# A change to a kernel

A Trainium2 kernel in raw Bass. Each change is traced through the code before it is run; then its result is given, and at the end why.

## The inputs

From the reference program:

~~~python
D_MODEL = 1024
BATCH = 1
SEQ = 2048
DEPTH = 1
DEC_BATCH = 8
DEC_SEQ = 1
PAST_LEN = 1024
PAGE_SIZE = 128
DN_HEADS = 4
DN_DK = 128
DN_DV = 128
CONV_W = 4
CHUNK = 64
AT_HEADS = 8
AT_HD = 64
DIL_PAIRS = ((128, 1), (512, 4), (2048, 16))
WIN_MAX = max(w for w, _ in DIL_PAIRS)
BAND_BLK = 128
NUM_BUCKETS = 32
MAX_DIST = 2048
FFN_HIDDEN = -(-8 * D_MODEL // (3 * 256)) * 256
PLE_DIM = 256
RMS_EPS = 1e-6
DN_QK = DN_HEADS * DN_DK
DN_V = DN_HEADS * DN_DV
CONV_CH = 2 * DN_QK + DN_V
AT_W = AT_HEADS * AT_HD
MIX_W = DN_V + AT_W
IN_SPLITS = (CONV_CH, CONV_CH + DN_V, CONV_CH + DN_V + DN_HEADS, CONV_CH + DN_V + 2 * DN_HEADS,
             CONV_CH + DN_V + 2 * DN_HEADS + AT_W, CONV_CH + DN_V + 2 * DN_HEADS + 2 * AT_W)
IN_COLS = CONV_CH + DN_V + 2 * DN_HEADS + 3 * AT_W
kernel_name = 'hybrid_gated_delta_dilated_swa_step'
~~~

The reference program's inputs, by name, type and shape:

~~~text
x_prompt: float32 [1, 2048, 1024]
x_sample: float32 [8, 1, 1024]
cache_conv: float32 [1, 8, 3, 1536]
state_delta: float32 [1, 8, 4, 128, 128]
cache_win_k: float32 [1, 8, 1024, 8, 64]
cache_win_v: float32 [1, 8, 1024, 8, 64]
p_prompt: float32 [1, 1, 2048, 256]
p_sample: float32 [1, 8, 1, 256]
rel_bias: float32 [32, 8]
g_pre_mix: float32 [1, 1024]
w_in: float32 [1, 1024, 3592]
conv_w: float32 [1, 4, 1536]
a_log: float32 [1, 4]
dt_bias: float32 [1, 4]
g_dn_out: float32 [1, 128]
w_out: float32 [1, 1024, 1024]
g_post_mix: float32 [1, 1024]
g_pre_ffn: float32 [1, 1024]
w_gate_up: float32 [1, 1024, 5632]
w_down: float32 [1, 2816, 1024]
g_post_ffn: float32 [1, 1024]
w_ple_proj: float32 [1, 256, 1024]
w_ple_gate: float32 [1, 1024, 1024]
g_ple: float32 [1, 1024]
~~~

## The kernel

This version passes the check below. Parts that the changes do not touch are left out, as marked.

~~~python
from contextlib import ExitStack
import numpy as np
import concourse.bass as bass
from concourse import mybir
F32 = mybir.dt.float32
F32R = mybir.dt.float32r
ALU = mybir.AluOpType
ACT = mybir.ActivationFunctionType
AX_X = mybir.AxisListType.X
P = 128
D = 1024
S = 2048
NSAMP = 8
TB = 412
NB = 5
TOK = NB * TB
KD = D // P
HEADS, DK = 4, 128
AH, HD = 8, 64
FF = 2816
KF = FF // P
PLE = 256
KP = PLE // P
EPS = 1e-6
BIG = 1e30
DILS = (1, 4, 16)
UROW = AH * HD + 2 * AH
PAST = 1024
def allocators(nc, ctx):
    semaphores = []
    def sbuf(name, shape, dtype):
        return ctx.enter_context(nc.sbuf_tensor(name, shape, dtype))
    def psum(name, shape, dtype):
        return ctx.enter_context(nc.psum_tensor(name, shape, dtype))
    def sem(name):
        semaphores.append(nc.alloc_semaphore(name))
        return semaphores[-1]
    def clear():
        nc.clear_and_free_semaphores(semaphores)
        nc.all_engine_barrier()
    ctx.callback(clear)
    return sbuf, psum, sem
def landed(tile, par, per_tile=1):
    return (tile - par) * (8 * per_tile) + 16 * per_tile
def hi_lo_products(pe, out, w_hi, w_lo, a_hi, a_lo, first, last):
    pe.matmul(out, w_hi, a_hi, start=first, stop=False)
    pe.matmul(out, w_lo, a_hi, start=False, stop=False)
    return pe.matmul(out, w_hi, a_lo, start=False, stop=last)
N_DN, N_Z, N_AT = 12, 4, 12
NT = N_DN + N_Z + N_AT
ROW = 2088
SAMP0 = 3 + S
HALF = KD // 2
RING = 4
NU = 2 * NB
LATE_BANKS = (5, 6, 0, 1, 2)
MEAN_BANK = 7
def norm_and_input_projection(nc, t):
    with ExitStack() as ctx:
        sbuf, psum, sem = allocators(nc, ctx)
        h_hi = sbuf("pa_h_hi", [P, KD, TOK], F32R)
        h_lo = sbuf("pa_h_lo", [P, KD, TOK], F32R)
        work = sbuf("pa_work", [P, 2 * ROW + RING * HALF * TB], F32)
        w_raw = sbuf("pa_w", [P, 2, KD * P], F32)
        w_hi = sbuf("pa_whi", [P, 2, KD * P], F32R)
        w_lo = sbuf("pa_wlo", [P, 2, KD * P], F32R)
        rstd = sbuf("pa_rstd", [P, TOK], F32)
        gain = sbuf("pa_gain", [P, KD], F32)
        eps = sbuf("pa_eps", [P, 1], F32)
        ones_mean = sbuf("pa_ones", [P, P], F32)
        conv_w = sbuf("pa_convw", [P, N_DN * 4], F32)
        ps = psum("pa_proj", [P, 8, 512], F32)
        gain_loaded = sem("pa_gain_loaded")
        conv_w_loaded = sem("pa_conv_w_loaded")
        consts_set = sem("pa_consts_set")
        x_loaded = [sem(f"pa_x_loaded{r}") for r in range(RING)]
        squares_done = sem("pa_squares_done")
        adds_done = sem("pa_adds_done")
        halves_summed = sem("pa_halves_summed")
        roots_done = sem("pa_roots_done")
        rstd_done = sem("pa_rstd_done")
        h_hi_done = sem("pa_h_hi_done")
        h_lo_done = sem("pa_h_lo_done")
        zeros_set = sem("pa_zeros_set")
        w_loaded = [sem(f"pa_w_loaded{par}") for par in range(2)]
        w_hi_done = sem("pa_w_hi_done")
        w_lo_done = sem("pa_w_lo_done")
        proj_done = sem("pa_proj_done")
        evacuated = sem("pa_evacuated")
        gates_done = sem("pa_gates_done")
        taps_done = sem("pa_taps_done")
        conv_done = sem("pa_conv_done")
        silu_done = sem("pa_silu_done")
        perm4_done = sem("pa_perm4_done")
# ... lines 95 to 100 stand in the diff
        block = ctx.enter_context(nc.Block())
        raw = [work[:, i * ROW:(i + 1) * ROW] for i in range(2)]
        res = [work[:, (2 + i) * ROW:(3 + i) * ROW] for i in range(2)]
        r16 = work[:, 4 * ROW:5 * ROW]
        X0 = 2 * ROW
        HB_COLS = HALF * TB
        xh = [work[:, X0 + r * HB_COLS:X0 + (r + 1) * HB_COLS] for r in range(RING)]
        A0 = N_DN + N_Z
        CONV_COLS = SAMP0 + 4 * NSAMP - 3
        def samples(row, first, n):
            return row[:, SAMP0:SAMP0 + 4 * NSAMP].rearrange("p (b j) -> p b j", j=4)[:, :, first:first + n]
        def block_cols(b):
            return slice(b * TB, (b + 1) * TB)
        @block.sync
        def _(sp):
            def load_w(c, par):
                sp.dma_start(w_raw[:, par, :], t["w_in"][c]).then_inc(w_loaded[par], 16)
            def load_x(u):
                if u >= RING:
                    sp.wait_ge(halves_summed, u - RING + 1)
                k = u % 2 * HALF
                sp.dma_start(xh[u % RING].rearrange("p (k t) -> p k t", k=HALF),
                             t["xT"][u // 2][:, k:k + HALF, :]).then_inc(x_loaded[u % RING], 16)
            def load_ctx(c, par):
                sp.dma_start(samples(raw[par], 0, 3), t["cache_conv"][c]).then_inc(ctx_loaded[par], 16)
            sp.dma_start(gain[:, :], t["g_pre_mix"]).then_inc(gain_loaded, 16)
            load_x(0)
            load_w(0, 0)
            load_x(1)
            load_w(1, 1)
            load_x(2)
            load_x(3)
            sp.dma_start(conv_w[:, :], t["conv_w"]).then_inc(conv_w_loaded, 16)
            load_ctx(0, 0)
            load_ctx(1, 1)
            for u in range(RING, NU):
                load_x(u)
                if u == 5:
                    sp.wait_ge(w_lo_done, 1)
                    load_w(2, 0)
                if u == 6:
                    sp.wait_ge(w_lo_done, 2)
                    load_w(3, 1)
            def conv_tile(c, par, first, last):
# ... lines 145 to 158 stand in the diff
                conv_tile(2 * j, 0, False, False)
                conv_tile(2 * j + 1, 1, False, False)
            conv_tile(N_DN - 2, 0, False, True)
            conv_tile(N_DN - 1, 1, False, True)
            def gate_tile(c, par):
                sp.wait_ge(w_lo_done, c + 1)
                load_w(c + 2, par)
                sp.wait_ge(gates_done, c - (N_DN - 1))
                sp.dma_start(t["z"][c - N_DN], res[par][:, 0:TOK]).then_inc(z_stored[par], 16)
            for c in range(N_DN, A0):
                gate_tile(c, c % 2)
            def attn_tile(c, par, more):
                sp.wait_ge(w_lo_done, c + 1)
                if more:
                    load_w(c + 2, par)
                sp.wait_ge(evacuated, (c + 1) * NB)
                sp.dma_start(t["at"][c - A0], raw[par][:, 0:TOK]).then_inc(at_stored[par], 16)
                sp.wait_ge(perm4_done, c - (A0 - 1))
                sp.dma_start(t["at4"][c - A0], res[par][:, 0:S]).then_inc(at_stored[par], 16)
                sp.wait_ge(perm16_done, c - (A0 - 1))
                sp.dma_start(t["at16"][c - A0], r16[:, 0:S]).then_inc(at16_stored, 16)
            with sp.Fori(A0 // 2, (NT - 2) // 2) as j:
                attn_tile(2 * j, 0, True)
                attn_tile(2 * j + 1, 1, True)
            attn_tile(NT - 2, 0, True)
            attn_tile(NT - 1, 1, False)
# ... lines 185 to 191 stand in the diff
        @block.gpsimd
        def _(pool):
            pool.memset(ones_mean[:, :], 1.0 / D).then_inc(consts_set, 1)
            pool.memset(eps[:, :], EPS).then_inc(consts_set, 1)
            def split_lo(c, par):
                pool.wait_ge(w_hi_done, c + 1)
                pool.tensor_tensor(w_lo[:, par, :], w_raw[:, par, :], w_hi[:, par, :].bitcast(F32),
                                   ALU.subtract).then_inc(w_lo_done, 1)
            def add_squares(u):
                pool.wait_ge(squares_done, u + 1)
                x = xh[u % RING]
                pool.tensor_tensor(x[:, 0:2 * TB], x[:, 0:2 * TB], x[:, 2 * TB:4 * TB], ALU.add).then_inc(adds_done, 1)
            split_lo(0, 0)
            split_lo(1, 1)
            for u in range(NU):
                add_squares(u)
            with pool.Fori(1, NT // 2) as j:
                split_lo(2 * j, 0)
                split_lo(2 * j + 1, 1)
            split_lo(NT, 0)
        @block.scalar
        def _(act):
            act.wait_ge(consts_set, 2)
            def split_hi(c, par, products):
                act.wait_ge(w_loaded[par], landed(c, par))
                if products is not None:
                    act.wait_ge(proj_done, products)
                act.activation(w_hi[:, par, :], w_raw[:, par, :], ACT.Copy).then_inc(w_hi_done, 1)
            def prepare(u):
                b, k0 = u // 2, u % 2 * HALF
                act.wait_ge(x_loaded[u % RING], 16 * (u // RING + 1))
                for k in range(HALF):
                    m = act.activation(h_hi[:, k0 + k, block_cols(b)], xh[u % RING][:, k * TB:(k + 1) * TB], ACT.Copy,
                                       scale=gain[:, k0 + k:k0 + k + 1])
                m.then_inc(h_hi_done, 1)
            def square(u):
                act.wait_ge(h_lo_done, u + 1)
                act.activation(xh[u % RING], xh[u % RING], ACT.Square).then_inc(squares_done, 1)
            def root(b):
                act.wait_ge(halves_summed, 2 * b + 2)
                act.activation(rstd[:, block_cols(b)], ps[:, MEAN_BANK, 0:TB], ACT.Sqrt, bias=eps[:, 0:1]).then_inc(roots_done, 1)
            act.wait_ge(gain_loaded, 16)
            split_hi(0, 0, None)
            prepare(0)
            split_hi(1, 1, None)
            for u in range(1, NU):
                prepare(u)
                square(u - 1)
                if u >= 3 and u % 2:
                    root(u // 2 - 1)
            square(NU - 1)
            split_hi(2, 0, 2 * NB - 1)
            root(NB - 1)
            def conv_silu(c, par):
                act.wait_ge(conv_done, c + 1)
                act.activation(res[par][:, 0:CONV_COLS], res[par][:, 0:CONV_COLS], ACT.Silu).then_inc(silu_done, 1)
            conv_silu(0, 0)
            split_hi(3, 1, 2 * NB)
            conv_silu(1, 1)
            def conv_tile(c, par):
                split_hi(c + 2, par, (c + 1) * NB)
                conv_silu(c, par)
            with act.Fori(1, N_DN // 2) as j:
                conv_tile(2 * j, 0)
                conv_tile(2 * j + 1, 1)
            def gate_tile(c, par):
                split_hi(c + 2, par, (c + 1) * NB)
                act.wait_ge(evacuated, (c + 1) * NB)
                act.activation(res[par][:, 0:TOK], res[par][:, 0:TOK], ACT.Silu).then_inc(gates_done, 1)
            for c in range(N_DN, A0):
                gate_tile(c, c % 2)
            def attn_tile(c, par, more, first):
                if more:
                    split_hi(c + 2, par, (c + 1) * NB)
                act.wait_ge(evacuated, (c + 1) * NB)
                if not first:
                    act.wait_ge(at16_stored, (c - A0) * 16)
                act.activation(r16[:, 0:S].rearrange("p (r m) -> p r m", r=16),
                               raw[par][:, 0:S].rearrange("p (m r) -> p r m", r=16),
                               ACT.Copy).then_inc(perm16_done, 1)
            attn_tile(A0, 0, True, True)
            attn_tile(A0 + 1, 1, True, False)
            with act.Fori((A0 + 2) // 2, (NT - 2) // 2) as j:
                attn_tile(2 * j, 0, True, False)
                attn_tile(2 * j + 1, 1, True, False)
            attn_tile(NT - 2, 0, True, False)
            attn_tile(NT - 1, 1, False, False)
        @block.tensor
        def _(pe):
            pe.wait_ge(consts_set, 2)
            def mean(b):
                if b:
                    pe.wait_ge(roots_done, b)
                for u in (2 * b, 2 * b + 1):
                    pe.wait_ge(adds_done, u + 1)
                    for q in range(2):
                        m = pe.matmul(ps[:, MEAN_BANK, 0:TB], ones_mean[:, :], xh[u % RING][:, q * TB:(q + 1) * TB],
                                      start=u == 2 * b and q == 0, stop=u > 2 * b and q == 1)
                    m.then_inc(halves_summed, 1)
            def products(b, bank, par, first=False):
                for k in range(KD):
                    if first and k % HALF == 0:
                        pe.wait_ge(h_lo_done, 2 * b + k // HALF + 1)
                    w = slice(k * P, (k + 1) * P)
                    mm = hi_lo_products(pe, ps[:, bank, 0:TB], w_hi[:, par, w], w_lo[:, par, w],
                                        h_hi[:, k, block_cols(b)], h_lo[:, k, block_cols(b)], k == 0, k == KD - 1)
                mm.then_inc(proj_done, 1)
            def project(c, par):
                pe.wait_ge(w_lo_done, c + 1)
                for b in range(NB):
                    pe.wait_ge(evacuated, (c - 1) * NB + (b + 1))
                    products(b, b, par)
            for b in range(NB):
                if b == 0:
                    pe.wait_ge(w_lo_done, 1)
                products(b, b, 0, True)
                if b == 0:
                    pe.wait_ge(w_lo_done, 2)
                if b >= 2:
                    pe.wait_ge(evacuated, 2 * b - 3)
                products(b, LATE_BANKS[b], 1)
                mean(b)
            pe.wait_ge(w_lo_done, 3)
            for b in range(NB):
                pe.wait_ge(evacuated, (6, 8, 10, 10, 10)[b])
                products(b, b, 0)
            project(3, 1)
            with pe.Fori(2, NT // 2) as j:
                project(2 * j, 0)
                project(2 * j + 1, 1)
            project(NT, 0)
        @block.vector
        def _(dve):
            dve.wait_ge(gain_loaded, 16)
            dve.memset(raw[0][:, 0:3], 0.0).then_inc(zeros_set, 1)
            dve.memset(raw[1][:, 0:3], 0.0).then_inc(zeros_set, 1)
            def split_x(u):
                b, k0 = u // 2, u % 2 * HALF
                dve.wait_ge(h_hi_done, u + 1)
                for k in range(HALF):
                    m = dve.scalar_tensor_tensor(h_lo[:, k0 + k, block_cols(b)], xh[u % RING][:, k * TB:(k + 1) * TB],
                                                 gain[:, k0 + k:k0 + k + 1], h_hi[:, k0 + k, block_cols(b)].bitcast(F32),
                                                 ALU.mult, ALU.subtract)
                m.then_inc(h_lo_done, 1)
            def invert(b):
                dve.wait_ge(roots_done, b + 1)
                dve.reciprocal(rstd[:, block_cols(b)], rstd[:, block_cols(b)]).then_inc(rstd_done, 1)
                dve.wait_ge(rstd_done, b + 1)
            def conv_rows(b, par, bank):
                u = raw[par]
                n = min(TB, S - b * TB)
                m = dve.tensor_tensor(u[:, 3 + b * TB:3 + b * TB + n], ps[:, bank, 0:n], rstd[:, b * TB:b * TB + n], ALU.mult)
                if n < TB:
# ... lines 345 to 353 stand in the diff
                        m = dve.tensor_scalar(out[:, 0:CONV_COLS], u[:, 0:CONV_COLS], w, None, ALU.mult)
                    else:
                        dve.wait_ge(taps_done, c * 3 + j)
                        m = dve.scalar_tensor_tensor(out[:, 0:CONV_COLS], u[:, j:j + CONV_COLS], w,
# ... lines 358 to 364 stand in the diff
                dve.wait_ge(evacuated, (c + 1) * NB)
                taps(c, par)
            split_x(0)
            split_x(1)
            for b in range(NB):
                if b + 1 < NB:
                    split_x(2 * b + 2)
                    split_x(2 * b + 3)
                invert(b)
                dve.wait_ge(proj_done, 2 * b + 1)
                conv_rows(b, 0, b)
                dve.wait_ge(proj_done, 2 * b + 2)
                conv_rows(b, 1, LATE_BANKS[b])
# ... lines 378 to 385 stand in the diff
            def rows(c, into, parts):
                for b in range(NB):
                    dve.wait_ge(proj_done, c * NB + (b + 1))
                    dve.tensor_tensor(into[0:parts, block_cols(b)], ps[0:parts, b, 0:TB], rstd[0:parts, block_cols(b)],
# ... lines 390 to 396 stand in the diff
            def attn_tile(c, par, first, parts):
                if first:
                    dve.wait_ge(z_stored[par], 16 * (N_Z // 2))
                else:
                    dve.wait_ge(at_stored[par], landed(c - A0 - 2, par, 2))
                    dve.wait_ge(perm16_done, c - A0 - 1)
                rows(c, raw[par], parts)
                if parts == P:
                    dve.wait_ge(evacuated, (c + 1) * NB)
                    dve.tensor_copy(res[par][:, 0:S].rearrange("p (r m) -> p r m", r=4),
                                    raw[par][:, 0:S].rearrange("p (m r) -> p r m", r=4)).then_inc(perm4_done, 1)
            attn_tile(A0, 0, True, P)
            attn_tile(A0 + 1, 1, True, P)
            with dve.Fori((A0 + 2) // 2, NT // 2) as j:
                attn_tile(2 * j, 0, False, P)
                attn_tile(2 * j + 1, 1, False, P)
            attn_tile(NT, 0, False, 36)
CH = P
NC = S // CH
LEVELS = 7
C_IDENT, C_TRIU, C_TRIL, FULL_TILES = 0, 1, 2, 3
HALF_CH = CH // 2
IN_HALF = LEVELS - 1
def for_pairs(engine, n, step):
    with engine.Fori(0, n // 2) as j:
        step(2 * j, 0)
        step(2 * j + 1, 1)
    if n % 2:
        step(n - 1, 0)
def named(sem, prefix, names):
    return [sem(prefix + n) for n in names.split()]
def constant_tiles():
    i, j = np.arange(P)[:, None], np.arange(P)[None, :]
    tiles = [i == j, i <= j, i > j]
    own_half = [(p // HALF_CH * HALF_CH) + np.arange(HALF_CH) for p in range(P)]
    for level in range(-1, IN_HALF):
        full = (i == j) if level < 0 else ((i >> level + 1 == j >> level + 1) & ((i >> level) % 2 == 1) & ((j >> level) % 2 == 0))
        tiles.append(np.stack([full[p, own_half[p]] for p in range(P)]))
    return np.ascontiguousarray(np.concatenate(tiles, 1).astype(np.float32))
def heads(tile):
    return tile.rearrange("p (h j) -> p h j", h=HEADS)
def per_head(col):
    return col.rearrange("p (h o) -> p h o", o=1).broadcast_to([P, HEADS, P])
def all_heads(tile):
    return tile.rearrange("p (o j) -> p o j", o=1).broadcast_to([P, HEADS, P])
def all_heads_half(tile):
    return tile.rearrange("p (o j) -> p o j", o=1).broadcast_to([P, HEADS, HALF_CH])
def delta_and_attention(nc, t):
    with ExitStack() as ctx:
        sbuf, psum, sem = allocators(nc, ctx)
        C4 = HEADS * P
        H4 = HEADS * HALF_CH
        const = sbuf("pb_const", [P, FULL_TILES * P + LEVELS * HALF_CH], F32)
        logits = sbuf("pb_logits", [36, S], F32)
        lt = sbuf("pb_lt", [P, NC, 36], F32)
        alog = sbuf("pb_alog", [P, HEADS], F32)
        dtb = sbuf("pb_dtb", [P, HEADS], F32)
        beta = sbuf("pb_beta", [P, NC, HEADS], F32)
        g = sbuf("pb_g", [P, NC, HEADS], F32)
        gtmp = sbuf("pb_gtmp", [P, NC, HEADS], F32)
        gc = sbuf("pb_gc", [P, NC, HEADS], F32)
        egc = sbuf("pb_egc", [P, NC, HEADS], F32)
        ekd = sbuf("pb_ekd", [P, NC, HEADS], F32)
        raw = sbuf("pb_raw", [P, 12, P], F32)
        zg = sbuf("pb_z", [P, C4], F32)
        squares = sbuf("pb_squares", [P, 8, P], F32)
        ones = sbuf("pb_one", [P, P], F32)
        ss = sbuf("pb_ss", [P, 8], F32)
        rr = sbuf("pb_rr", [P, 8], F32)
        coef = sbuf("pb_coef", [P, HEADS], F32)
        betag = sbuf("pb_betag", [P, NC, HEADS], F32)
        kn, kbg, kdec, qn, vb, knT, qnT, gbc, gd, E, egr, XT, U, WT, vnew, S_, intra, qdec, osq, orr, o, o_raw = (
            sbuf("pb_" + n, [P, C4], F32) for n in
            "kn kbg kdec qn vb knT qnT gbc gd E egr XT U WT vnew S intra qdec osq orr o o_raw".split())
        L, L21, M, X, XTh_, Y, Z = (sbuf("pb_" + n, [P, H4], F32) for n in "L L21 M X XTh Y Z".split())
        B = sbuf("pb_B", [P, IN_HALF, H4], F32)
        gain = sbuf("pb_gain", [P, 1], F32)
        eps = sbuf("pb_eps", [P, 1], F32)
        ones_mean = sbuf("pb_ones", [P, P], F32)
        qkv = [sbuf(f"pb_qkv{v}", [P, 2, 12 * P], F32) for v in range(len(DILS))]
# ... lines 477 to 534 left out
        def _(sp):
# ... lines 536 to 538 left out
            sp.dma_start(logits[:, :], t["ba"][:, 0:S]).then_inc(const_loaded, 16)
            sp.dma_start(alog[:, :], t["a_log"].partition_broadcast(P)).then_inc(rate_loaded, 16)
            sp.dma_start(dtb[:, :], t["dt_bias"].partition_broadcast(P)).then_inc(rate_loaded, 16)
            def load_raw(c):
                sp.dma_start(raw[:, :, :], t["dn"].rearrange("n p s -> p n s")[:, :, bass.ds(c * CH, CH)]).then_inc(raw_loaded, 16)
# ... lines 544 to 597 left out
        def _(pool):
# ... lines 599 to 620 left out
            def chunk(c, first=False, last=False):
# ... lines 622 to 638 left out
                if not last:
# ... lines 640 to 649 left out
            chunk(NC - 1, last=True)
# ... lines 651 to 750 left out
        def _(pe):
# ... lines 752 to 772 left out
            def score_pair(c, par, j):
# ... lines 774 to 776 left out
                for n in range(2):
                    for unit, half in halves(par, j):
                        last = n == 1 and half == 1
                        for step in (j, j + 1):
# ... lines 781 to 784 left out
                            if last:
# ... lines 786 to 819 left out
            def turn_raw(c, n):
                pe.wait_ge(raw_loaded, c * 16 + 16)
                for h in range(HEADS):
                    m = pe.transpose(col(bank(n), h), raw[:, 4 - 4 * n + h, :], ident)
                m.then_inc(kq_raw_turned, 1)
            def chunk(c, par, more=True, begun=False):
# ... lines 826 to 833 left out
                for h in range(HEADS):
                    m = pe.transpose(col(bank(2), h), raw[:, 8 + h, :], ident)
# ... lines 836 to 1064 left out
QB = S // P
# ... lines 1066 to 1079 left out
def bias_rows(t, sbuf, ps, sem):
# ... lines 1081 to 1125 left out
    def head_rows(sp, into, first, last, signal):
        sp.wait_ge(copied, 4 * NV)
        for h in range(AH):
            sp.dma_start(into[h:NBH:AH, :, :], rows[h:NBH:AH, :, h, first:last]).then_inc(signal, 16)
# ... lines 1130 to 1132 left out
PADS = TOK - S
# ... lines 1134 to 1136 left out
def samples(nc, t):
    with ExitStack() as ctx:
        sbuf, psum, sem = allocators(nc, ctx)
# ... lines 1140 to 1218 left out
        def _(sp):
            sp.dma_start(new[:, :, :], t["at"].rearrange("n p s -> p n s")[:, :, S:S + NSAMP]).then_inc(new_loaded, 16)
# ... lines 1221 to 1223 left out
            sp.dma_start(by_head(a_log_in), t["ba"][32:32 + HEADS, S:S + NSAMP].partition_broadcast(P)).then_inc(loaded, 16)
            sp.dma_start(alog[:, :], t["a_log"].partition_broadcast(P)).then_inc(loaded, 16)
            sp.dma_start(dtb[:, :], t["dt_bias"].partition_broadcast(P)).then_inc(loaded, 16)
            sp.dma_start(by_head(b_log), t["ba"][0:HEADS, S:S + NSAMP].partition_broadcast(P)).then_inc(loaded, 16)
            sp.dma_start(by_head(z), t["z"].rearrange("n p s -> p n s")[:, :, S:S + NSAMP]).then_inc(loaded, 16)
# ... lines 1229 to 1245 left out
            sp.dma_start(t["mix"].rearrange("n p s -> p n s")[:, HEADS:2 * HEADS, S:TOK], out[:, :, :]).then_inc(stored, 16)
            sp.wait_ge(out_ready, 1)
            sp.dma_start(t["mix"].rearrange("n p s -> p n s")[:, 0:HEADS, S:TOK],
# ... lines 1249 to 1477 left out
MIX_BLOCKS = ((0, 384), (384, 768), (768, 1152), (1152, 1536), (1536, 1792), (1792, TOK))
NMB = len(MIX_BLOCKS)
MW = 384
NTILE = S // P
# ... lines 1482 to 1492 left out
def merge_and_project(nc, t):
    with ExitStack() as ctx:
        sbuf, psum, sem = allocators(nc, ctx)
# ... lines 1496 to 1505 left out
        samples = sbuf("mc_samples", [P, HEADS, PADS], F32)
# ... lines 1507 to 1535 left out
        SAMPLE0 = S - MIX_BLOCKS[LAST][0]
        def width(b):
            return MIX_BLOCKS[b][1] - MIX_BLOCKS[b][0]
        def tiles(b):
            return range(MIX_BLOCKS[b][0] // P, min(MIX_BLOCKS[b][1], S) // P) if b < NMB else range(0)
# ... lines 1541 to 1544 left out
        def segments(b):
            first, last = MIX_BLOCKS[b]
            cuts = [first] + [n for n in range(TB, TOK, TB) if first < n < last] + [last]
# ... lines 1548 to 1560 left out
        def _(sp):
# ... lines 1562 to 1597 left out
            sp.dma_start(samples[:, :, :], t["mix"].rearrange("k p t -> p k t")[:, HEADS:2 * HEADS, S:TOK]).then_inc(samples_loaded, 16)
# ... lines 1599 to 1624 left out
        def _(pool):
# ... lines 1626 to 1644 left out
            for b in range(NMB):
# ... lines 1646 to 1650 left out
                if b == LAST - 1:
                    pool.wait_ge(samples_hi, 1)
                    pool.tensor_tensor(mix_lo[:, LAST % 2, HEADS:KD, SAMPLE0:SAMPLE0 + PADS], samples[:, :, :],
# ... lines 1654 to 1656 left out
        def _(act):
# ... lines 1658 to 1675 left out
            def split_samples():
                act.wait_ge(samples_loaded, 16)
                act.wait_ge(prod_done, (LAST - 1) * KD)
                act.activation(mix_hi[:, LAST % 2, HEADS:KD, SAMPLE0:SAMPLE0 + PADS], samples[:, :, :], ACT.Copy).then_inc(samples_hi, 1)
# ... lines 1680 to 1731 left out
        def _(pe):
# ... lines 1733 to 1743 left out
            def products(b, j, first=0, last=KD):
# ... lines 1745 to 1749 left out
                for k in range(first, last):
# ... lines 1751 to 1759 left out
                if last == KD:
# ... lines 1761 to 1923 left out
PAIRS = 3
# ... lines 1925 to 1935 left out
def gate_and_up(nc, t, shifted, kept_scope):
    with ExitStack() as ctx:
# ... lines 1938 to 1941 left out
        sbuf, psum, sem = allocators(nc, ctx)
# ... lines 1943 to 2008 left out
        def _(sp):
# ... lines 2010 to 2050 left out
            last = PAIRS - 1
            g0 = last * KF
# ... lines 2053 to 2061 left out
            for g in range(NG - 3, NG):
                store(g, g % KF, g % 2, last)
# ... lines 2064 to 2317 left out
def down_projection_and_embedding_gate(nc, t, kept, w_raw, kept_scope):
    with ExitStack() as ctx:
# ... lines 2320 to 2336 left out
        sbuf, psum, sem = allocators(nc, ctx)
# ... lines 2338 to 2421 left out
        def a_raw(first, last):
            return kept[:, first:last, :] if last <= KEPT else a_rest[:, first - KEPT:last - KEPT, :]
        @block.sync
        def _(sp):
# ... lines 2426 to 2493 left out
            for b in range(NB):
# ... lines 2495 to 2504 left out
                if b < NB - 2:
                    sp.wait_ge(y_stored[par], landed(b, par, 2))
# ... lines 2507 to 2540 left out
        def _(act):
# ... lines 2542 to 2575 left out
            def split_gx(b, par):
                if isinstance(b, int) and b == 0:
                    act.wait_ge(a_read, LAST * (KH - 1) + 8)
                act.wait_ge(gx_loaded[par], landed(b, par))
# ... lines 2580 to 2592 left out
            def block_work(b, more, last=False):
                for j in range(KD):
# ... lines 2595 to 2597 left out
                    if j == 0 and (last or not isinstance(b, int)):
# ... lines 2599 to 2601 left out
                    if j == KD - 3 and last:
                        split_p(0)
                        split_wp()
                    if j == KD - 1:
                        if more:
                            split_a(b + 1)
                        if last:
# ... lines 2609 to 2722 left out
        def _(dve):
# ... lines 2724 to 2745 left out
            def scale(first, last):
                for k in range(first, last):
# ... lines 2748 to 2844 left out
SCRATCH = {"dn": (12, P, S), "dn_samp": (12, P, NSAMP), "z": (4, P, TOK), "at4": (12, P, S), "at16": (12, P, S),
           "ba": (36, TOK), "bias_flat": (len(DILS), FLAT), "U": (len(DILS), S, UROW), "mix": (KD, P, TOK),
           "x1": (P, KD, TOK), "a": (KF, P, TOK), "x2": (NB, P, KD, TB)}
RESULTS = {"y": (NB, P, KD, TB), "at": (12, P, TOK), "conv_tail": (12, P, 3), "conv_samp": (12, P, NSAMP, 3),
           "delta": (HEADS, P, P), "new_state": (NSAMP, HEADS, P, P),
           "new_cache_k": (NSAMP, PAST, AH * HD), "new_cache_v": (NSAMP, PAST, AH * HD)}
def build(nc, t):
    for name, shape in SCRATCH.items():
        t[name] = nc.dram_tensor("scratch_" + name, list(shape), F32, kind="Internal").ap()
    with nc.semaphore("caches_shifted") as shifted:
        norm_and_input_projection(nc, t)
        samples(nc, t)
# ... lines 2857 to 2866 left out
def blocks_of(prompt, sample, k):
    x = np.zeros((TOK, k * P), np.float32)
    x[:S] = prompt
    x[S:S + NSAMP] = sample
    return np.ascontiguousarray(x.reshape(NB, TB, k, P).transpose(0, 3, 2, 1)).reshape(NB, P, k, TB)
def layouts(i):
    dn_cols = (N_DN + N_Z) * P
# ... lines 2874 to 2880 left out
    return {
# ... lines 2882 to 2884 left out
        "conv_w": np.ascontiguousarray(i["conv_w"][0].reshape(4, N_DN, P).transpose(2, 1, 0)).reshape(P, 4 * N_DN),
        "cache_conv": np.ascontiguousarray(i["cache_conv"][0].reshape(NSAMP, 3, N_DN, P).transpose(2, 3, 0, 1)),
# ... lines 2887 to 2907 left out
def kernel(**inputs):
# ... lines 2909 to 2921 left out
    k_prompt, v_prompt = (r["at"][4 * n:4 * n + 4, :, 0:S].reshape(AH * HD, S).T.reshape(1, 1, S, AH, HD) for n in (1, 2))
    channels = N_DN * P
    return (y[:S].reshape(1, S, D), y[S:S + NSAMP].reshape(NSAMP, 1, D),
            r["conv_tail"].reshape(channels, 3).T.reshape(1, 1, 3, channels),
            r["delta"].reshape(1, 1, HEADS, DK, DK), k_prompt, v_prompt,
            r["conv_samp"].transpose(2, 3, 0, 1).reshape(1, NSAMP, 3, channels),
            r["new_state"].reshape(1, NSAMP, HEADS, DK, DK),
            r["new_cache_k"].reshape(1, NSAMP, PAST, AH, HD), r["new_cache_v"].reshape(1, NSAMP, PAST, AH, HD))
~~~

## The check

Each version is built for the chip and then run in the instruction-level simulator with its race detector on. The run must end, and the outputs must be finite and agree with the reference within bounds. A version can fail by a data race, a semaphore race, a deadlock, NaN or inf, wrong values, a read of memory that it has not written, or a refusal by the build. The simulator fills memory that was never written with NaN and refuses most reads of bytes that still belong to an earlier tile.

## Change 1, to the kernel above

~~~diff
--- before.py
+++ after.py
@@ -95,6 +95,7 @@
         perm16_done = sem("pa_perm16_done")
         ctx_loaded = [sem(f"pa_ctx_loaded{par}") for par in range(2)]
         dn_stored = [sem(f"pa_dn_stored{par}") for par in range(2)]
+        tails_stored = [sem(f"pa_tails_stored{par}") for par in range(2)]
         z_stored = [sem(f"pa_z_stored{par}") for par in range(2)]
         at_stored = [sem(f"pa_at_stored{par}") for par in range(2)]
         at16_stored = sem("pa_at16_stored")
@@ -145,14 +146,16 @@
                 if not first:
                     sp.wait_ge(w_lo_done, c + 1)
                     load_w(c + 2, par)
+                sp.wait_ge(evacuated, (c + 1) * NB)
+                sp.dma_start(t["conv_tail"][c], raw[par][:, S:S + 3]).then_inc(tails_stored[par], 16)
+                sp.dma_start(t["conv_samp"][c], samples(raw[par], 1, 3)).then_inc(tails_stored[par], 16)
+                sp.wait_ge(conv_done, c + 1)
+                if not last:
+                    sp.wait_ge(tails_stored[par], landed(c, par, 2))
+                    load_ctx(c + 2, par)
                 sp.wait_ge(silu_done, c + 1)
                 sp.dma_start(t["dn"][c], res[par][:, 0:S]).then_inc(dn_stored[par], 16)
                 sp.dma_start(t["dn_samp"][c], samples(res[par], 0, 1), allow_slow_non_contiguous=True).then_inc(dn_stored[par], 16)
-                sp.dma_start(t["conv_tail"][c], raw[par][:, S:S + 3]).then_inc(dn_stored[par], 16)
-                sp.dma_start(t["conv_samp"][c], samples(raw[par], 1, 3)).then_inc(dn_stored[par], 16)
-                if not last:
-                    sp.wait_ge(dn_stored[par], landed(c, par, 4))
-                    load_ctx(c + 2, par)
             conv_tile(0, 0, True, False)
             conv_tile(1, 1, True, False)
             with sp.Fori(1, (N_DN - 2) // 2) as j:
@@ -185,7 +188,8 @@
             sp.wait_ge(evacuated, (NT + 1) * NB)
             sp.dma_start(t["ba"], raw[0][0:36, 0:TOK]).then_inc(at_stored[0], 16)
             for par in range(2):
-                sp.wait_ge(dn_stored[par], 64 * (N_DN // 2))
+                sp.wait_ge(dn_stored[par], 32 * (N_DN // 2))
+                sp.wait_ge(tails_stored[par], 32 * (N_DN // 2))
                 sp.wait_ge(z_stored[par], 16 * (N_Z // 2))
                 sp.wait_ge(at_stored[par], 32 * (N_AT // 2) + (0 if par else 16))
             sp.wait_ge(at16_stored, 16 * N_AT)
@@ -345,9 +349,11 @@
                     m = dve.tensor_tensor(samples(u, 3, 1), ps[:, bank, n:n + NSAMP].rearrange("p (b o) -> p b o", o=1),
                                           rstd[:, S:S + NSAMP].rearrange("p (b o) -> p b o", o=1), ALU.mult)
                 m.then_inc(evacuated, 1)
-            def taps(c, par):
+            def taps(c, par, first=False):
                 u, out = raw[par], res[par]
                 dve.wait_ge(ctx_loaded[par], landed(c, par))
+                if not first:
+                    dve.wait_ge(dn_stored[par], landed(c - 2, par, 2))
                 for j in range(4):
                     w = conv_w[:, bass.ds(c * 4 + j, 1)]
                     if j == 0:
@@ -358,7 +364,7 @@
                                                      out[:, 0:CONV_COLS], ALU.mult, ALU.add)
                     m.then_inc(conv_done if j == 3 else taps_done, 1)
             def conv_tile(c, par):
-                dve.wait_ge(dn_stored[par], landed(c - 2, par, 4))
+                dve.wait_ge(tails_stored[par], landed(c - 2, par, 2))
                 for b in range(NB):
                     dve.wait_ge(proj_done, c * NB + (b + 1))
                     conv_rows(b, par, b)
@@ -378,8 +384,8 @@
             dve.wait_ge(zeros_set, 2)
             dve.wait_ge(conv_w_loaded, 16)
             dve.wait_ge(evacuated, 2 * NB)
-            taps(0, 0)
-            taps(1, 1)
+            taps(0, 0, True)
+            taps(1, 1, True)
             with dve.Fori(1, N_DN // 2) as j:
                 conv_tile(2 * j, 0)
                 conv_tile(2 * j + 1, 1)
@@ -390,7 +396,7 @@
                                       ALU.mult).then_inc(evacuated, 1)
             for c in range(N_DN, A0):
                 if c < N_DN + 2:
-                    dve.wait_ge(dn_stored[c % 2], 64 * (N_DN // 2))
+                    dve.wait_ge(dn_stored[c % 2], 32 * (N_DN // 2))
                 else:
                     dve.wait_ge(z_stored[c % 2], landed(c - N_DN - 2, c % 2))
                 rows(c, res[c % 2], P)
~~~

### Trace

1. The hunks in order.
 - Semaphores: adds the pair `tails_stored[par]`.
 - Sync `conv_tile`: the `conv_tail` and `conv_samp` stores from `raw[par]` move ahead of the silu wait, behind `wait_ge(evacuated, (c + 1) * NB)`, and now count on `tails_stored`. `load_ctx(c + 2, par)` moves behind `conv_done` and `tails_stored`.
 - Sync end: `dn_stored` totals 32 * 6, and a `tails_stored` wait of 32 * 6 is added.
 - Vector `taps`: waits on `dn_stored` at `landed(c - 2, par, 2)` unless `first`.
 - Vector `conv_tile`: waits on `tails_stored` at `landed(c - 2, par, 2)` instead of `dn_stored`.
 - The first two `taps` calls pass `True`.
 - Vector gate loop: waits for `dn_stored` at 32 * 6.

2. Counts. Each conv tile gives 32 to `dn_stored[par]` and 32 to `tails_stored[par]`. `landed(c, par, 2)` is (c - par) * 16 + 32, so c = 0 gives 32, c = 2 gives 64, c = 10 gives 192. Six tiles per parity give 192 = 32 * 6. Vector at c = 2 asks `tails_stored[0] >= 32`, and at c = 11 asks `tails_stored[1] >= 160`, which is five tiles. The counts agree.

3. Could two tiles' DMAs fill one count? The tail stores of c + 2 are issued after `evacuated` reaches (c + 3) * NB. For c >= 2 those increments follow Vector's wait for tile c's full count. For the `dn` stores of c + 2, `silu_done` at c + 3 follows `conv_done`, which follows the `dn_stored` wait in `taps`. Neither semaphore has a second tile in flight at its waits, apart from anything wrong with the value of `evacuated` for the first tiles, which is next.

4. Does `evacuated >= (c + 1) * NB` mean that tile c is fully in `raw` when c = 0? The Vector prologue loops over b and calls `conv_rows(b, 0, b)` and then `conv_rows(b, 1, LATE_BANKS[b])`, each ending in `m.then_inc(evacuated, 1)`. The values run: tile 0 block 0 is 1, tile 1 block 0 is 2, tile 0 block 1 is 3, tile 1 block 1 is 4, tile 0 block 2 is 5. Sync at c = 0 waits for 5. Only blocks 0 to 2 of tile 0 are then in place, columns 3 to 1238. The final block of tile 0 gives 9 and that of tile 1 gives 10.

5. What does the early store read? `raw[0][:, S:S + 3]` is columns 2048 to 2050. Block 4 starts at token 1648 and has n = min(412, 400) = 400, so it writes columns 1651 to 2050. The store's bytes are exactly block 4's last three, written at `evacuated` 9. The `memset` covers only columns 0 to 2. `raw[0]` is `work[:, 0:2088]`, while the x ring starts at 4176, so no other writer touches them. The old order waited on `silu_done`, which follows `conv_done`, and `taps(0, 0)` began after `evacuated, 2 * NB`. That protection is gone.

6. Can something else delay Sync until block 4? Before `conv_tile(0, ...)`, Sync's last prologue wait is in `load_x(9)`: `halves_summed >= 6`, given by `mean(2)`. The `w_lo_done` waits are 1 and 2. With `first` true, `conv_tile(0)` skips its own `w_lo_done` wait. Block 4 cannot even be prepared until x unit 9 is loaded, and Vector has `split_x(8)`, `split_x(9)` and two more inversions to do after count 5. The DMA is therefore released long before the write. Nothing makes the block 4 write at `conv_rows(4, 0, 4)` wait for the store either: Vector's prologue has no `tails_stored` wait. This is an unordered read and write on the same SBUF bytes, and the read will usually find unwritten memory.

7. For c = 1 Sync waits for 10, and all ten prologue evacuations are counted by then. For c = 2 the wait is 15, and from there rows come tile by tile, so `evacuated` means what the line assumes.

8. `conv_samp` reads `samples(raw[par], 1, 3)`, slots j = 1, 2, 3. Slot 3 comes from Vector; slots 1 and 2 come from the DMA of `load_ctx`. Who orders that DMA before the store? Before the change, `taps` waited on `ctx_loaded`, and `conv_done`, `silu_done` carried that to Sync. Now the store precedes the `conv_done` wait, and `conv_rows` has no `ctx_loaded` wait. Both DMAs are issued from Sync, but the Trainium skill's DMA page states that two DMAs through the same engine or queue are not ordered, and that a dependent one needs the first's completion semaphore. At c = 2, `load_ctx(2, 0)` is issued in tile 0's turn and `evacuated >= 15` proves nothing about it. This may be a second data race, for every conv tile.

9. Is the new context load itself safe against readers? `load_ctx(c + 2)` follows `conv_done >= c + 1`, so the taps have read `raw`, and follows `tails_stored` at `landed(c, par, 2)`. Vector's rows of c + 2 write slot 3 and prompt columns while context fills slots 0 to 2, so those elements are disjoint. This closes.

10. Writes to `res[par]`: `taps(c)` now waits for `dn_stored` of c - 2, 32 at c = 2, before its first multiply. The two `first` calls have no earlier `dn` store. Gate `rows` into `res` wait for 192, all six tiles. This closes.

11. Of the store semaphores, `attn_tile(A0, 0, True, P)` waits only on `z_stored[0] >= 32` and then writes `raw[0]`. Tile 10's tail stores now count only on `tails_stored[0]`. With `last` true, Sync does not wait on it, and Vector's last wait on it, at c = 10, covers tiles up to 8. The former 64 * 6 wait on `dn_stored` in the gate loop included the tail stores. Completion of the z stores does not order the older DMAs. A third unordered pair remains, though with ample time in practice.

12. Deadlock: `evacuated`, `conv_done` and `silu_done` for tile c do not depend on the later lines of Sync's tile c, and `load_w(c + 2)` still goes first. The `dn_stored` wait of `taps(c)` needs stores issued in turn c - 2. No cycle appears. The semaphore race question closes with steps 2 and 3.

13. Forecast. The first fault met is at tile 0: `conv_tail` is released at `evacuated` 5 while its columns arrive at 9, with no order in either direction. The `conv_samp` store beside it may race with the context load on every tile, and tile 10's tail stores race with attention rows. The tail read could also surface as unwritten memory or NaN in `conv_tail`, but with a race detector running and three unordered pairs, a data race is the likeliest first report.

Verdict before the run: it fails with a data race (chance of passing: 2 in 100).

### Result

The version read memory that it had not written, or went out of bounds.

~~~text
RuntimeError: Attempt to read data for sbuf tensor pa_work (id: 8) accessed memory that's uninitialized
~~~

## Trying a fix

Step 4 found it: the uninitialized read in `pa_work` fits the `conv_tail` store of `raw[0]`, released at `evacuated` 5, before tile 0's block 4 at 9. The repair needs a true tile 0 count, plus, going by the review, the orders missing in steps 8 and 11.

~~~diff
--- before.py
+++ after.py
@@ -147,6 +147,7 @@
                     sp.wait_ge(w_lo_done, c + 1)
                     load_w(c + 2, par)
-                sp.wait_ge(evacuated, (c + 1) * NB)
+                sp.wait_ge(evacuated, 2 * NB if first else (c + 1) * NB)
                 sp.dma_start(t["conv_tail"][c], raw[par][:, S:S + 3]).then_inc(tails_stored[par], 16)
+                sp.wait_ge(ctx_loaded[par], landed(c, par))
                 sp.dma_start(t["conv_samp"][c], samples(raw[par], 1, 3)).then_inc(tails_stored[par], 16)
                 sp.wait_ge(conv_done, c + 1)
@@ -404,4 +405,5 @@
                 if first:
                     dve.wait_ge(z_stored[par], 16 * (N_Z // 2))
+                    dve.wait_ge(tails_stored[par], 32 * (N_DN // 2))
                 else:
                     dve.wait_ge(at_stored[par], landed(c - A0 - 2, par, 2))
~~~

Tiles 0 and 1 now wait for 10 evacuations, `conv_samp` waits for its own context load, and attention rows wait for all 192 tail increments. Each awaited DMA is issued before its wait, so no deadlock cycle appears. The remaining risk is that Vector's rows of tile c no longer follow `conv_done` of c - 2 through a semaphore; program order on Vector, with the `taps_done` waits of tile c - 1 between, should cover that. Chance of passing: 88 in 100.

The patched version passed the check.

The run confirms that the patched version passes the check; it was not run on a chip. The patch cures the early store but adds more order than needed. The text before the patch says "the orders missing in steps 8 and 11", yet step 11's order was not missing: `z_stored` at 32 already covered those reads. The attention wait gives up only slack; count 9 would also do for tile 0.

## Why change 1 failed

The deciding rule is in the code: where two interleaved tiles raise one counter, a count shows one tile's completion only if it is taken from the order of the increments, and `(c + 1) * NB` at c = 0 is not. Before the change, `silu_done` protected the stores, through `taps` behind `evacuated, 2 * NB` and `ctx_loaded`. For the context slots, the Trainium skill's DMA page asks for the earlier DMA's completion semaphore. A chip would be harmed too, since the DMA could store stale bytes.

The trace in hindsight. Steps 4 to 6 reached the cause. Step 13 went wrong in ranking: "a data race is the likeliest first report". Step 6 itself had the store released long before the first write of its columns, so the read of unwritten memory should have led.

Step 11 is also false: "Completion of the z stores does not order the older DMAs". The hazard there is a read of `raw` followed by an overwrite. Within one queue of one DMA engine, a later packet's write comes after an earlier packet's read. The z stores cover 128 partitions, hence all 16 engines by the Trainium skill's DMA page, and Sync issues them after tile 10's tail stores, so `z_stored` at 32 covers those reads. Step 13 repeats the error where it says that "tile 10's tail stores race with attention rows" and counts three unordered pairs. The patched version's `tails_stored` wait in `attn_tile` follows that error and is harmless.

Step 8 was right to look for a wait, because a read after an earlier DMA's write is not ordered by one queue alone. The patched version adds the `ctx_loaded` wait. No run shows that it is needed.

To carry over. When a store moves from a late signal to a shared counter, replay the prologue's increment order: with two tiles interleaved, the steady formula `(c + 1) * NB` is met before tile 0's last block. If the bytes have no earlier writer, forecast an unwritten read ahead of a race.
